# A change to a kernel

A Trainium2 kernel in raw Bass. Each change is traced through the code before it is run; then its result is given, and at the end why.

## The inputs

From the reference program:

~~~python
D_MODEL = 1024
BATCH = 1
SEQ = 256
DEPTH = 1
GRID_W = 64
HEAD_DIM = 64
NA_HEADS = 8
NA_WIN_H = 8
NA_WIN_W = 16
GQA_HEADS = 8
GQA_KV_HEADS = 2
Q_BLOCK = 128
ROPE_THETA = 10000.0
PEER_HEADS = 8
PEER_NKEYS = 128
PEER_EXPERTS = PEER_NKEYS * PEER_NKEYS
PEER_QDIM = 256
PEER_HALF = PEER_QDIM // 2
PEER_TOPK = 16
PEER_CHUNK = 128
EPS = 1e-6
NA_WIDTH = NA_HEADS * HEAD_DIM
GQA_Q_WIDTH = GQA_HEADS * HEAD_DIM
GQA_KV_WIDTH = GQA_KV_HEADS * HEAD_DIM
IN_SPLITS = (NA_WIDTH, NA_WIDTH, NA_WIDTH, GQA_Q_WIDTH, GQA_KV_WIDTH, GQA_KV_WIDTH, D_MODEL, D_MODEL)
IN_WIDTH = sum(IN_SPLITS)
IN_SPLIT_POINTS = tuple(int(p) for p in np.cumsum(IN_SPLITS)[:-1])
GDN_HEADS = 4
GDN_DK = 128
GDN_DV = 128
HG_HEADS = 4
HG_DK = 128
HG_DV = 128
GDN_QK = GDN_HEADS * GDN_DK
GDN_V = GDN_HEADS * GDN_DV
HG_K = HG_HEADS * HG_DK
HG_V = HG_HEADS * HG_DV
D_MIX = GDN_V + HG_V
D_IN = 2 * GDN_QK + 2 * GDN_V + 2 * GDN_HEADS + 2 * HG_K + 2 * HG_V
CONV_K = 4
CHUNK = 64
N_EXPERTS = 64
def setup_inputs(seed=0):
    out = dict(first_inputs(seed))
    for name, value in second_inputs(seed + 1).items():
        if name != "x":
            out[name + "_2"] = value
    return out
def setup_inputs(seed=0):
    import zlib
    import numpy as np
    out = dict(_drawn_inputs(seed))
    spreads = {}
    factors = {'norm1_w_2': 3.744,
     'gdn_norm_w_2': 34.458,
     'hg_lb_2': 8.0,
     'hg_norm_w_2': 28.356,
     'final_norm_w_2': 8.798,
     'norm2_w_2': 8.0,
     'router_bias_2': 7.302}
    for name, (base, spread) in spreads.items():
        noise = np.random.default_rng([zlib.crc32(name.encode()), seed]).standard_normal(out[name].shape)
        drawn = base * np.exp(spread * noise) if base else spread * noise
        out[name] = jnp.asarray(drawn.astype(out[name].dtype))
    for name, factor in factors.items():
        out[name] = (out[name] * factor).astype(out[name].dtype)
    return out
~~~

## The kernel

This version passes the check below. Parts that the changes do not touch are left out, as marked.

~~~python
from contextlib import ExitStack
import numpy as np
import concourse.bass as bass
from concourse import mybir
F32 = mybir.dt.float32
U32 = mybir.dt.uint32
ALU = mybir.AluOpType
ACT = mybir.ActivationFunctionType
AX = mybir.AxisListType.X
P = 128
SLOT = 2048
NS = 8
NEG = -1e30
# ... lines 14 to 20 stand in the diff
        ("rb", 64), ("fin", 1024)]
def offsets(spec):
    at, out = 0, {}
    for name, n in spec:
        out[name] = (at, n)
        at += n
    return out, at
CO, CN = offsets(CONSTS)
VO, VN = offsets(VECS)
RO, RN = offsets(ROWS)
class Lane:
    def __init__(self, sem, strict):
        self.sem, self.strict, self.n, self.items, self.seen = sem, strict, 0, [], {}
    def wait(self, *toks):
        for sem, value in toks:
            if self.seen.get(id(sem), 0) < value:
                self.items.append((sem, value, None))
                self.seen[id(sem)] = value
    def last(self):
        return (self.sem, self.n)
    def do(self, fn, *toks):
        if self.strict and self.n:
            self.wait(self.last())
        self.wait(*toks)
        self.n += 1
        self.items.append((self.sem, 1, fn))
        return (self.sem, self.n)
    def free(self, fn, *toks):
        self.wait(*toks)
        self.n += 1
        self.items.append((self.sem, 1, fn))
        return (self.sem, self.n)
    def quiet(self, fn, *toks):
        self.wait(*toks)
        self.items.append((None, 0, fn))
# ... lines 56 to 64 stand in the diff
            else:
                fn(eng).then_inc(sem, value)
class Banks:
    def __init__(self, ps, which, readers):
        self.ps, self.which, self.readers, self.at = ps, which, readers, 0
    def take(self, lane):
        b = self.which[self.at % len(self.which)]
        self.at += 1
        lane.wait(*self.readers.get(b, []))
        self.readers[b] = []
        return b, self.ps[:, b, :]
class Stream:
    def __init__(self, ring, sems):
        self.ring, self.sems, self.units = ring, sems, []
    def next(self, src):
        n = len(self.units)
        cols = src.shape[-1]
        slot = n % NS
        self.units.append([src, cols, None])
# ... lines 84 to 91 stand in the diff
            lane.dma(self.ring[:, slot * SLOT:slot * SLOT + cols], src, self.sems[slot])
class Arena:
    def __init__(self, t, size):
        self.t, self.size, self.at, self.top = t, size, 0, 0
    def __call__(self, *shape, parts=P):
        n = int(np.prod(shape))
        v = self.t[0:parts, self.at:self.at + n]
        self.at += n
        self.top = max(self.top, self.at)
        assert self.at <= self.size, (self.at, self.size)
        if len(shape) == 2:
            v = v.rearrange("p (a b) -> p a b", b=shape[1])
        elif len(shape) == 3:
            v = v.rearrange("p (a b c) -> p a b c", b=shape[1], c=shape[2])
        elif len(shape) == 4:
            v = v.rearrange("p (a b c d) -> p a b c d", b=shape[1], c=shape[2], d=shape[3])
        return v
def program(nc, I, out, dbg):
    ctx = ExitStack()
    with ctx:
        def sem(name):
            return ctx.enter_context(nc.semaphore(name))
        SIZE = 53200
# ... lines 115 to 120 stand in the diff
        A = Lane(sem("s_scalar"), True)
        G = Lane(sem("s_pool"), True)
# ... lines 123 to 129 stand in the diff
        HT = mem(8, 256)
        MOD = mem(6144)
        CST = mem(CN)
        VEC = mem(VN)
        SM = mem(256)
        base = mem.at
        def const(name):
            a, n = CO[name]
            return CST[:, a:a + n]
        def vec(name):
            a, n = VO[name]
            return VEC[:, a:a + n]
        ident, ones = const("ident"), const("ones")
        eps = const("eps")
        def row_load(name, dst, s, *toks):
            a, n = RO[name]
            A.dma(dst, I["rows"][0:1, a:a + n].to_broadcast([P, n]), s, *toks)
        A.dma(X, I["x"].rearrange("(t p) d -> p t d", p=P), s_x)
        A.dma(CST, I["consts"], s_const)
        A.dma(VEC, I["vecs"], s_vec)
        t_const, t_vec, t_x = (s_const, 16), (s_vec, 16), (s_x, 16)
        readers = {}
        rot = Banks(ps, list(range(8)), readers)
        def mm(o, lhsT, rhs, start, stop, *toks, inc=False):
            def fn(e):
                return e.matmul(o, lhsT, rhs, start=start, stop=stop)
            return T.free(fn, *toks) if inc else T.quiet(fn, *toks)
        def tr(o, in_, *toks, inc=False, n=P):
# ... lines 158 to 175 stand in the diff
            return A.do(lambda e: e.activation(o, a, f, bias=bias, scale=scale, accum_out=accum), *toks)
        def recip(o, a, *toks):
            return V.do(lambda e: e.reciprocal(o, a), *toks)
        def rsum(o, a, *toks):
            return V.do(lambda e: e.tensor_reduce(o, a, AX, ALU.add), *toks)
        def rmax(o, a, *toks):
            return V.do(lambda e: e.tensor_reduce(o, a, AX, ALU.max), *toks)
        def fence():
            toks = [x.last() for x in (T, V, A, G) if x.n]
            for x in (T, V, A, G):
                x.wait(*toks)
        def bc(a, shape):
            return a.to_broadcast(shape)
# ... lines 189 to 192 left out
        def turn(dst, src, evac, *toks):
            last = None
            for t in range(2):
                for q in range(2):
                    b, pb = rot.take(T)
                    for j in range(4):
                        c = 4 * q + j
                        tok = tr(pb[:, j * 128:(j + 1) * 128], src[:, t, c * 128:(c + 1) * 128], *toks, inc=j == 3)
                    last = evac(dst[:, 4 * q:4 * q + 4, t * 128:(t + 1) * 128],
                                pb.rearrange("p (j n) -> p j n", j=4), 4 * q, tok)
                    readers[b] = [last]
            return last
        def dump(name, ap_, *toks):
            if name in dbg:
# ... lines 207 to 209 left out
                for x in (T, V, A, G):
                    x.wait((s_dbg, 16 * dbg["n"]))
        mem.at = base
        SC = SM[:, 0:2]
        XN = mem(2, 1024)
        JK = mem(1024)
        T.wait(t_const)
        V.wait(t_const)
        A.wait(t_const)
# ... lines 219 to 222 left out
        def evac_n1(o, i, c, tok, g=n1):
            return tt(o, i, bc(g[:, c:c + 4].unsqueeze(2), [P, 4, 128]), ALU.mult, tok, t_vec)
        t_h = turn(HT, XN, evac_n1, tok)
        mem.at = base
        for x in (V, A, G, T):
            x.wait(T.last(), V.last(), A.last())
# ... lines 229 to 259 left out
        T.wait(t_h)
# ... lines 261 to 296 left out
        for t in range(2):
# ... lines 298 to 306 left out
            sin = const("sin")[:, t * 64:(t + 1) * 64].rearrange("p (a b c) -> p a b c", a=2, b=2)
            q4 = q.rearrange("p h (a b c) -> p h a b c", a=2, b=2)
            r4 = R1.rearrange("p h (a b c) -> p h a b c", a=2, b=2)
# ... lines 310 to 318 left out
            b2, pb2 = rot.take(T)
            for j in range(4):
                tr(pb[:, j * 128:(j + 1) * 128], R2[:, 2 * j:2 * j + 2, :].rearrange("p h d -> p (h d)"), tok)
            for j in range(2):
                t2 = tr(pb2[:, j * 128:(j + 1) * 128],
# ... lines 324 to 331 left out
        mem.at = mark2
# ... lines 333 to 344 left out
        def scores(i):
            kind, t, h = work[i]
            b, pb = rot6.take(T)
            lo = 64 * (h % 2)
# ... lines 349 to 356 left out
            if kind == 0:
                prev = [info[i - 2]["exp"]] if i >= 2 else []
# ... lines 359 to 362 left out
                src = s
            else:
                rmax(m, pb[:, 0:256], tok)
                src = pb[:, 0:256]
            tk = ts(m, m, -1.0, None, ALU.mult, None)
            prev = [info[i - 3]["tr"]] if i >= 3 else []
# ... lines 369 to 372 left out
        def turns(i):
# ... lines 374 to 377 left out
            prev = [info[i - 3]["pv"]] if i >= 3 else []
# ... lines 379 to 382 left out
        def values(i):
            kind, t, h = work[i]
# ... lines 385 to 392 left out
            if h == 7:
# ... lines 394 to 398 left out
                b, p2 = rot6.take(T)
# ... lines 400 to 403 left out
                V.wait(tok)
# ... lines 405 to 414 left out
        TM = mem(2, 512)
        for j in range(2):
            na, ua, ta = st.next(I["w_pa"][j])
            nb, ub, tb = st.next(I["w_pb"][j])
            for m in range(4):
# ... lines 420 to 426 left out
                t1 = TM[:, c % 2, :]
# ... lines 428 to 432 left out
        for j in range(4):
# ... lines 434 to 437 left out
            T.wait(t_mg)
# ... lines 439 to 441 left out
        mem.at = base
# ... lines 443 to 449 left out
        mem.at = base
        XN = mem(2, 1024)
        JK = mem(1024)
# ... lines 453 to 455 left out
        t_h = turn(HT, XN, lambda o, i, c, tok: evac_n1(o, i, c, tok, g=vec("n2")), tok)
        fence()
        mem.at = base
        SCR = mem(2, 16, 128)
# ... lines 460 to 472 left out
        s_sk = sem("s_sk")
        mem.at = mem_peer
# ... lines 475 to 477 left out
        for j in range(8):
            n, u, tok = st.next(I["w_q"][j])
            def cb(p, t, j=j):
                prev = [tq[j - 2]] if j >= 2 else []
# ... lines 482 to 493 left out
            V.wait(tk)
            for t_ in range(2):
                for p_ in range(2):
                    hp = 2 * j + p_
                    s, s2 = SCR[:, t_, hp, :], S2[:, 0:128]
# ... lines 499 to 501 left out
        iota = const("iota")
# ... lines 503 to 534 left out
        mem.at = mem_peer
# ... lines 536 to 540 left out
        T.wait(*[x for b in range(4) for x in readers.get(b, [])])
        g_pe, b_free, a_free = {}, {}, {}
        def build(half):
            for g in range(32):
                bo, ao = BO[:, g % 2, :, :], AO[:, g % 2, :, :]
                V.wait(*[b_free[k] for k in ((half, g - 2),) if k in b_free])
                if g < 2 and half:
                    V.wait(g_pe["last"])
# ... lines 549 to 564 left out
        acc = [ps[:, b, :] for b in range(4)]
        hid_last = []
        units = {}
# ... lines 568 to 622 left out
        mem.at = base
        SH1, SC1, G1, SH2, SC2, G2 = [MOD[:, i * 1024:(i + 1) * 1024] for i in range(6)]
        s_rw2 = sem("s_rw2")
        XN = mem(2, 1024)
        JK = mem(1024)
# ... lines 628 to 630 left out
        V.wait((s_rw2, 32))
# ... lines 632 to 641 left out
        def evac_plain(o, i, c, tok):
            return copy(o, i, tok)
        t_h = turn(HT, XN, evac_plain, tok)
        fence()
        mem.at = base
        GA = mem(2, 512)
        GB = mem(2, 512)
        IB = mem(2, 512)
        QB = mem(4, 256)
        KB = mem(4, 256)
        LF = mem(4, 256)
        QKV = mem(12, 256)
# ... lines 654 to 663 left out
        tk = tt(LBT[:, 4:8], lb[:, 4:8], LM, ALU.subtract)
        tk = act(LBT, LBT, ACT.Exp, tk)
# ... lines 666 to 671 left out
        for j in range(16):
            n, u, tok = st.next(I["w_in2"][j])
            if j < 6:
# ... lines 675 to 678 left out
                for c in (2 * j, 2 * j + 1):
# ... lines 680 to 684 left out
                    V.wait(A.last())
# ... lines 686 to 690 left out
            elif j < 10:
                def cb(p, t, j=j):
# ... lines 693 to 698 left out
                    A.wait(k)
# ... lines 700 to 711 left out
        b, pb = rot.take(T)
# ... lines 713 to 717 left out
        mem.at = mark3
# ... lines 719 to 724 left out
        tk = act(x1, pb[0:4, 256:512], ACT.Identity, bias=dt)
        readers[b] = [tk]
        act(TMP[0:4, 1, :], x1, ACT.Abs)
        act(TMP[0:4, 1, :], TMP[0:4, 1, :], ACT.Exp, scale=-1.0)
        tk = act(TMP[0:4, 1, :], TMP[0:4, 1, :], ACT.Ln, bias=const("one")[0:4, :])
# ... lines 730 to 745 left out
        tk = V.last()
        for w, (src, dst) in enumerate(((beta, BROW), (gl, GROW))):
# ... lines 748 to 755 left out
        b, pb = rot.take(T)
        for w, src in enumerate((beta, gl)):
# ... lines 758 to 761 left out
        readers[b] = [r]
        SQ = mem(8, 256)
        qk = QKV[:, 0:8, :]
        tk = act(SQ, qk, ACT.Square)
# ... lines 766 to 772 left out
        tk = ts(QKV[:, 0:4, :], QKV[:, 0:4, :], float(128) ** -0.5, None, ALU.mult, None)
        QN, KN = QKV[:, 0:4, :], QKV[:, 4:8, :]
        fence()
        mem.at = mark3 + 256 * 5 + 256 * 8
        KBT = mem(4, 256)
        tk = tt(KBT, KN, BROW, ALU.mult)
        EG = mem(4, 128)
        KPT = mem(4, 128)
        QDT = mem(4, 128)
# ... lines 782 to 784 left out
        VT = mem(2, 512)
        KTOK = mem(512)
        for q in range(3):
            b, pb = rot.take(T)
            for h in range(4):
                src = QKV[:, 8 + h, q * 128:(q + 1) * 128] if q < 2 else KN[:, h, 0:128]
# ... lines 791 to 797 left out
        tk = tt(TL, GROW[:, :, 127:128].rearrange("p a b -> p (a b)"), COL[:, 1, 0, :], ALU.subtract)
        tk = act(TL, TL, ACT.Exp, tk)
# ... lines 800 to 803 left out
        AT = mem(2, 4, 128)
        TT_ = mem(2, 4, 128)
        RT = mem(2, 4, 128)
        XX = mem(2, 4, 128)
        LMK = BROW.rearrange("p h n -> p (h n)").rearrange("p (t h n) -> p t h n", t=2, h=4)
        OA = QKV[:, 8:12, :].rearrange("p c n -> p (c n)").rearrange("p (t n) -> p t n", t=2)
        SS = TMP[:, 0:2, :].rearrange("p a n -> p (a n)")
# ... lines 811 to 826 left out
        for k in range(7):
            for t in range(2):
# ... lines 829 to 831 left out
                for h in range(4):
                    t1 = mm(pb[:, h * 128:(h + 1) * 128], LMK[:, t, h, :], TT_[:, t, h, :], True, True, tk, inc=h == 3)
# ... lines 834 to 836 left out
                b2, pb2 = rot.take(T)
                for h in range(4):
                    mm(pb[:, h * 128:(h + 1) * 128], RT[:, t, h, :], XX[:, t, h, :], True, True, r)
                    t1 = mm(pb2[:, h * 128:(h + 1) * 128], XX[:, t, h, :], RT[:, t, h, :], True, True, inc=h == 3)
# ... lines 841 to 844 left out
        VNEW = XX
        for t in range(2):
            s = slice(t * 128, (t + 1) * 128)
            if t:
                b, pb = rot.take(T)
                for h in range(4):
                    t1 = mm(pb[:, h * 128:(h + 1) * 128], KPT[:, h, :], SS[:, h * 128:(h + 1) * 128], True, True,
# ... lines 852 to 855 left out
            for h in range(4):
                t1 = mm(pb[:, h * 128:(h + 1) * 128], RT[:, t, h, :], VT[:, t, h * 128:(h + 1) * 128], True, True,
# ... lines 858 to 861 left out
            for h in range(4):
                o = pb[:, h * 128:(h + 1) * 128]
                t1 = mm(o, AT[:, t, h, :], VNEW[:, t, h, :], True, t == 0, r, inc=(t == 0 and h == 3))
                if t:
                    t1 = mm(o, QDT[:, h, :], SS[:, h * 128:(h + 1) * 128], False, True, inc=h == 3)
            r2 = copy(OA[:, t, :], pb, t1)
            readers[b] = [r2]
            if t == 0:
                b, pb = rot.take(T)
                for h in range(4):
                    t1 = mm(pb[:, h * 128:(h + 1) * 128], KTOK[:, h * 128:(h + 1) * 128], VNEW[:, 0, h, :], True, True,
# ... lines 873 to 877 left out
        mem.at = mark3 - 12 * 256
# ... lines 879 to 881 left out
        OA = OAK
        OB = mem(2, 512)
        AT = mem(2, 4, 128)
        D = mem(2, 4, 256)
        QE = mem(2, 4, 256)
        KE = mem(2, 4, 256)
        SS = mem(512)
        EB_ = mem(4, 256)
        KTOK = mem(512)
        for t in range(2):
            s = slice(t * 128, (t + 1) * 128)
            b, pb = rot.take(T)
            for h in range(4):
                t1 = mm(pb[:, h * 128:(h + 1) * 128], KB[:, h, s], QB[:, h, s], True, True, inc=h == 3)
# ... lines 896 to 900 left out
        for k in range(7):
            m = 1 << k
            nb = 1024 // (2 * m)
# ... lines 904 to 910 left out
            prev = [pe_lv[k - 2]] if k >= 2 else []
            t1 = tt(QE[:, k % 2, :, :], QB, Dk, ALU.mult, tk, *prev)
            t2 = tt(KE[:, k % 2, :, :], KB, Dk, ALU.mult, tk, *prev, L=G)
            V.wait(t2)
            for t in range(2):
                s = slice(t * 128, (t + 1) * 128)
                b, pb = rot.take(T)
                for h in range(4):
                    tk = mm(pb[:, h * 128:(h + 1) * 128], KE[:, k % 2, h, s], QE[:, k % 2, h, s], True, True,
                            t1, t2, inc=h == 3)
# ... lines 921 to 925 left out
        tk = act(EB_[:, :, 128:256], LF[:, :, 128:256], ACT.Exp, V.last())
        tk = tt(EB_[:, :, 128:256], EB_[:, :, 128:256], QB[:, :, 128:256], ALU.mult, tk)
        tk = tt(EB_[:, :, 0:128], bc(LF[:, :, 127:128], [P, 4, 128]), LF[:, :, 0:128], ALU.subtract)
        tk = act(EB_[:, :, 0:128], EB_[:, :, 0:128], ACT.Exp, tk)
        tk = tt(EB_[:, :, 0:128], EB_[:, :, 0:128], KB[:, :, 0:128], ALU.mult, tk)
        b, pb = rot.take(T)
        for h in range(4):
            t1 = tr(pb[:, h * 128:(h + 1) * 128], EB_[:, h, 0:128], tk, inc=h == 3)
        r = copy(KTOK, pb, t1)
        readers[b] = [r]
        b, pb = rot.take(T)
        for h in range(4):
            t1 = mm(pb[:, h * 128:(h + 1) * 128], KTOK[:, h * 128:(h + 1) * 128], IB[:, 0, h * 128:(h + 1) * 128],
                    True, True, r, inc=h == 3)
        t_ss = copy(SS, pb, t1)
        readers[b] = [t_ss]
        for t in range(2):
            b, pb = rot.take(T)
            for h in range(4):
                o = pb[:, h * 128:(h + 1) * 128]
                t1 = mm(o, AT[:, t, h, :], IB[:, t, h * 128:(h + 1) * 128], True, t == 0, t_ss,
                        inc=(t == 0 and h == 3))
                if t:
                    t1 = mm(o, EB_[:, h, 128:256], SS[:, h * 128:(h + 1) * 128], False, True, inc=h == 3)
            r2 = copy(OB[:, t, :], pb, t1)
# ... lines 951 to 953 left out
        mem.at = mark3 - 12 * 256 + 2048
        ON = mem(2, 1024)
        RWG = mem(640)
        JK = mem(512)
        s_rw3 = sem("s_rw3")
        row_load("gdn", RWG[:, 0:128], s_rw3)
        row_load("hg", RWG[:, 128:640], s_rw3)
        V.wait((s_rw3, 32))
        s4 = SM[:, 172:176]
        for t in range(2):
# ... lines 964 to 976 left out
            stt(ob, ob, s4[:, 0:1], RWG[:, 128:640], ALU.mult, ALU.mult)
            tok = tt(ON[:, t, 512:1024], ob, GB[:, t, :], ALU.mult)
        t_h = turn(HT, ON, evac_plain, tok)
        T.wait(t_h)
        MT = mem(2, 2, 256)
        for j in range(4):
            n, u, tok = st.next(I["w_out2"][j])
            def cb(p, t, j=j):
                c = slice(j * 256, (j + 1) * 256)
                m = MT[:, j % 2, :, :]
                r = tt(m, p, bc(G1[:, c].unsqueeze(1), [P, 2, 256]), ALU.mult, t)
                tt(X[:, :, c], X[:, :, c], m, ALU.add)
                return r
# ... lines 990 to 996 stand in the diff
        s_rw4 = sem("s_rw4")
        row_load("n2b", RWM[:, 0:1024], s_rw4)
        row_load("rb", RWM[:, 1024:1088], s_rw4)
        V.wait((s_rw4, 32))
        ts(JK, SC2, 1.0, None, ALU.add, None)
        tt(RWM[:, 0:1024], RWM[:, 0:1024], JK, ALU.mult)
# ... lines 1003 to 1010 stand in the diff
        SEL = mem(2, 64)
        GS = mem(8, 8)
        GV = mem(8)
        V8 = mem(8)
        I8 = mem(8).bitcast(U32)
        F8 = mem(8)
        OH = mem(8, 64)
        GM = mem(8)
# ... lines 1019 to 1024 stand in the diff
            for k in range(8):
                tk = mm(pb[:, 0:64], HT[:, k, t * 128:(t + 1) * 128], wr[:, k, :], k == 0, k == 7, inc=k == 7)
            sc, se = SCO[:, t, :], SEL[:, t, :]
            tk = act(sc, pb[:, 0:64], ACT.Sigmoid, tk)
            readers[b] = [tk]
            tt(se, sc, RWM[:, 1024:1088], ALU.add, tk)
            for g in range(8):
                V.free(lambda e, g=g, se=se: e.max(out=GS[:, g, :], in_=se[:, 8 * g:8 * g + 8]), V.last())
            tt(GV, GS[:, :, 0:1].rearrange("p a b -> p (a b)"), GS[:, :, 1:2].rearrange("p a b -> p (a b)"), ALU.add)
            V.do(lambda e: e.max(out=V8, in_=GV))
            V.do(lambda e: e.max_index(out=I8, in_max=V8, in_values=GV))
            copy(F8, I8)
            o4 = OH[:, 0:4, 0:8]
            tt(o4, bc(iota[:, 0:8].unsqueeze(1), [P, 4, 8]), bc(F8[:, 0:4].unsqueeze(2), [P, 4, 8]), ALU.is_equal)
            rsum(GM, o4.rearrange("p k e -> p e k"))
            ts(GM, GM, 1.0, -NEG, ALU.subtract, ALU.mult)
            e3 = EM.rearrange("p (g e) -> p g e", g=8)
            tt(e3, se.rearrange("p (g e) -> p g e", g=8), bc(GM.unsqueeze(2), [P, 8, 8]), ALU.add)
            V.do(lambda e: e.max(out=V8, in_=EM))
            V.do(lambda e: e.max_index(out=I8, in_max=V8, in_values=EM))
# ... lines 1045 to 1050 stand in the diff
            tk = ts(GT[:, t, :], EM, z1, 2.5, ALU.mult, ALU.mult)
            b, pb = rot.take(T)
# ... lines 1053 to 1141 stand in the diff
            S.emit(eng)
        @block.scalar
        def _(eng):
            A.emit(eng)
        @block.vector
        def _(eng):
            V.emit(eng)
        @block.tensor
        def _(eng):
            T.emit(eng)
        @block.gpsimd
        def _(eng):
            G.emit(eng)
def top16(V, s, s2, v0, v1, i0, i1):
    n = s.shape[-1]
    s2 = s2[:, 0:n]
# ... lines 1158 to 1162 left out
def constants():
    c = np.zeros((P, CN), np.float32)
    def put(name, v):
        a, n = CO[name]
        c[:v.shape[0], a:a + n] = v.reshape(v.shape[0], n)
# ... lines 1168 to 1175 left out
    put("level", np.stack(lv, 1))
    sel = np.zeros((4, 4, P))
    for h in range(4):
        sel[h, h] = 1
    put("sel", sel)
    inv = np.float32(10000.0) ** (-np.arange(16, dtype=np.float32) / np.float32(16))
    tok = np.arange(256)
    ar = (tok // 64).astype(np.float32)[:, None] * inv[None]
    ac = (tok % 64).astype(np.float32)[:, None] * inv[None]
    cos = np.concatenate([np.cos(ar), np.cos(ar), np.cos(ac), np.cos(ac)], 1)
    sin = np.concatenate([-np.sin(ar), np.sin(ar), -np.sin(ac), np.sin(ac)], 1)
    put("cos", cos.reshape(2, P, 64).transpose(1, 0, 2))
    put("sin", sin.reshape(2, P, 64).transpose(1, 0, 2))
# ... lines 1189 to 1194 stand in the diff
    return np.ascontiguousarray(w.reshape(K // P, P, N // n, n).transpose(2, 1, 0, 3)).reshape(N // n, P, K // P * n)
def chunks(v):
    return v.reshape(-1, P).T
def layout(x):
    d = {"x": x["x"][0], "consts": constants()}
    v = np.zeros((P, VN), np.float32)
    def put(name, a):
        o, n = VO[name]
        v[:a.shape[0], o:o + n] = a.reshape(a.shape[0], n)
    put("n1", chunks(x["norm1_g"][0]))
    put("n2", chunks(x["norm2_g"][0]))
    put("c", chunks(x["c_2"][0]))
    put("conv", x["conv_w_2"][0].reshape(4, 12, P).transpose(2, 1, 0))
# ... lines 1208 to 1224 left out
    d["na_bias"] = np.ascontiguousarray(bias.reshape(2, P, 8, 256).transpose(1, 0, 2, 3))
    d["w_in"] = columns(x["w_in"][0], 256)
    d["w_pa"] = columns(x["w_proj_a"][0], 512)
    d["w_pb"] = columns(x["w_proj_b"][0], 512)
    d["w_out"] = columns(x["w_out"][0], 256)
    d["w_q"] = columns(x["peer_w_q"][0], 256)
    d["subkeys"] = np.ascontiguousarray(x["peer_sub_keys"][0].transpose(3, 0, 1, 2)).reshape(P, 2048)
    u = x["peer_u"][0].reshape(P, P, 8, P).transpose(0, 3, 2, 1).reshape(P, P, 1024)
    d["peer"] = np.concatenate([u, x["peer_v"][0].reshape(P, P, 1024)], 2)
    d["b_ada"] = x["b_ada_2"]
    d["w_ada"] = np.ascontiguousarray(x["w_ada_2"][0].reshape(8, P, 3, 2048).transpose(0, 2, 1, 3))
# ... lines 1236 to 1246 stand in the diff
    import numpy as _np
    import concourse.bacc as _bacc
    from concourse import mybir as _mybir
    from concourse.bass_utils import run_bass_kernel_spmd as _run
    nc = _bacc.Bacc("TRN2", target_bir_lowering=False, num_devices=1)
    arrays, I = {}, {}
    for name, a in layout({k: _np.asarray(v) for k, v in inputs.items()}).items():
        a = _np.ascontiguousarray(a)
        arrays[f"in_{name}"] = a
        I[name] = nc.dram_tensor(f"in_{name}", a.shape, _mybir.dt.from_np(a.dtype), kind="ExternalInput").ap()
    out = nc.dram_tensor("out_0", (256, 1024), _mybir.dt.float32, kind="ExternalOutput").ap()
    program(nc, I, out, {})
    r = _run(nc, [arrays], core_ids=[0])
    return r.results[0]["out_0"].reshape(1, 256, 1024)
~~~

## The check

Each version is built for the chip and then run in the instruction-level simulator with its race detector on. The run must end, and the outputs must be finite and agree with the reference within bounds. A version can fail by a data race, a semaphore race, a deadlock, NaN or inf, wrong values, a read of memory that it has not written, or a refusal by the build. The simulator fills memory that was never written with NaN and refuses most reads of bytes that still belong to an earlier tile. The race detector takes semaphore waits and drains, with what follows from them, as order. Queue order serves between TensorE's matmuls and transposes, except in the row-tile case below; on another engine it does not order a compute instruction's write after an earlier compute instruction's read, whatever the distance. It also counts as data races, when nothing orders them, two engines on one PSUM bank and 32-partition quadrant, reads included; two matmuls from different row tiles of one tiling mode into one bank and quadrant; and two Pool instructions in which different Q7 cores both read or both write the same 16 partitions, the cores being counted from each operand's start partition. A wait on an engine's compute instruction covers its earlier compute instructions. Most reads of SBUF or PSUM bytes last written under another tensor's name are refused, padding included.

## Change 1, to the kernel above

~~~diff
--- before.py
+++ after.py
@@ -14,7 +14,7 @@
 LOW = -3e38
 EPS = 1e-6
 CONSTS = [("ident", 128), ("ones", 128), ("triu", 128), ("level", 7 * 128), ("sel", 4 * 128), ("cos", 128),
-          ("sin", 128), ("iota", 128), ("eps", 1), ("one", 1)]
+          ("sin", 128), ("iota", 128), ("eps", 1), ("one", 1), ("strict", 128), ("tok", 2)]
 VECS = [("n1", 8), ("n2", 8), ("c", 8), ("conv", 48), ("lb", 8), ("w8", 64), ("router", 512), ("alog", 1),
         ("dt", 1)]
 ROWS = [("qn", 64), ("kn", 64), ("nf", 1024), ("n1b", 1024), ("gdn", 128), ("hg", 512), ("n2b", 1024),
@@ -56,9 +56,21 @@
     def dma(self, out, in_, sem, *toks):
         self.wait(*toks)
         self.items.append((sem, 16, lambda e: e.dma_start(out, in_)))
-    def emit(self, eng):
-        for sem, value, fn in self.items:
-            if fn is None:
+    def fork(self, sem):
+        side = Lane(sem, self.strict)
+        side.seen = dict(self.seen)
+        return side
+    def choose(self, flag, zero, other):
+        self.items.append(("branch", flag, (zero.items, other.items)))
+    def emit(self, eng, items=None):
+        for sem, value, fn in self.items if items is None else items:
+            if sem == "branch":
+                word = eng.value_load(value, min_val=0, max_val=1)
+                with eng.If(word == 0):
+                    self.emit(eng, fn[0])
+                with eng.Else():
+                    self.emit(eng, fn[1])
+            elif fn is None:
                 eng.wait_ge(sem, value)
             elif sem is None:
                 fn(eng)
@@ -84,8 +96,9 @@
         return n, self.ring[:, slot * SLOT:slot * SLOT + cols], (self.sems[slot], 16 * (n // NS + 1))
     def done(self, n, *toks):
         self.units[n][2] = toks
-    def queue(self, lane):
-        for n, (src, cols, _) in enumerate(self.units):
+    def queue(self, lane, lo, hi):
+        for n in range(lo, hi):
+            src, cols, _ = self.units[n]
             slot = n % NS
             if n >= NS:
                 lane.wait(*self.units[n - NS][2])
@@ -115,6 +128,8 @@
         big = ctx.enter_context(nc.sbuf_tensor("big", [P, SIZE], F32))
         ps = ctx.enter_context(nc.psum_tensor("ps", [P, 8, 512], F32))
         gscratch = nc.dram_tensor("gscratch", [64, 256], F32, kind="Internal").ap()
+        hs = nc.dram_tensor("hscratch", [256, 1024], F32, kind="Internal").ap()
+        ys = nc.dram_tensor("yscratch", [2048, 1024], F32, kind="Internal").ap()
         mem = Arena(big, SIZE)
         T = Lane(sem("s_tensor"), False)
         V = Lane(sem("s_vector"), True)
@@ -123,7 +138,7 @@
         S = Lane(sem("s_sync"), False)
         s_const, s_x, s_vec, s_bias, s_rows = sem("s_const"), sem("s_x"), sem("s_vec"), sem("s_bias"), sem("s_rows")
         s_b, s_gst, s_out, s_dbg = sem("s_b"), sem("s_gst"), sem("s_out"), sem("s_dbg")
-        s_gb = [sem(f"s_gb{i}") for i in range(2)]
+        s_hst = sem("s_hst")
         ring = mem(NS * SLOT)
         st = Stream(ring, [sem(f"s_ring{i}") for i in range(NS)])
         X = mem(2, 1024)
@@ -158,18 +173,18 @@
             def fn(e):
                 return e.transpose(o, in_, ident[0:n, 0:n])
             return T.free(fn, *toks) if inc else T.quiet(fn, *toks)
-        def tt(o, a, b, op, *toks, L=V):
-            return L.do(lambda e: e.tensor_tensor(o, a, b, op), *toks)
-        def ts(o, a, s1, s2, op0, op1, *toks, L=V):
+        def tt(o, a, b, op, *toks, L=None):
+            return (L or V).do(lambda e: e.tensor_tensor(o, a, b, op), *toks)
+        def ts(o, a, s1, s2, op0, op1, *toks):
             if op1 is None:
-                return L.do(lambda e: e.tensor_scalar(o, a, s1, None, op0), *toks)
-            return L.do(lambda e: e.tensor_scalar(o, a, s1, s2, op0, op1), *toks)
+                return V.do(lambda e: e.tensor_scalar(o, a, s1, None, op0), *toks)
+            return V.do(lambda e: e.tensor_scalar(o, a, s1, s2, op0, op1), *toks)
         def stt(o, a, s, b, op0, op1, *toks):
             return V.do(lambda e: e.scalar_tensor_tensor(out=o, in0=a, scalar=s, in1=b, op0=op0, op1=op1), *toks)
-        def copy(o, a, *toks, L=V):
+        def copy(o, a, *toks, L=None):
             if L is A:
                 return A.do(lambda e: e.activation(o, a, ACT.Copy), *toks)
-            return L.do(lambda e: e.tensor_copy(o, a), *toks)
+            return (L or V).do(lambda e: e.tensor_copy(o, a), *toks)
         def act(o, a, f, *toks, bias=0.0, scale=1.0, accum=None):
             if accum is None:
                 return A.do(lambda e: e.activation(o, a, f, bias=bias, scale=scale), *toks)
@@ -990,7 +1005,176 @@
             st.done(n, toks_(u, tok, 8, HT, cb))
         dump("xc", X, V.last())
         fence()
+        def by_slots():
+            XG = mem(4, 1024)
+            XT = mem(2, 8, 128)
+            SL = mem(2, 256)
+            HD = mem(2, 256)
+            HX = mem(2, 2, 128)
+            YB = mem(3, 1024)
+            gate = LIST
+            rots = Banks(ps, list(range(8)), readers)
+            s_g = [sem(f"s_gather{i}") for i in range(4)]
+            s_s = [sem(f"s_scatter{i}") for i in range(3)]
+            t0 = V.do(lambda e: e.memset(XG, 0.0))
+            got, xt, hx, t_tr, t_up, t_hd, t_ht, t_dn = {}, {}, {}, {}, {}, {}, {}, {}
+            def gather(e_):
+                G.wait(t0, *([t_tr[e_ - 4]] if e_ >= 4 else []))
+                G.items.append((s_g[e_ % 4], 16, lambda e: e.indirect_dma_start(
+                    XG[:, e_ % 4, :], None, hs, bass.IndirectOffsetOnAxis(ap=GI[:, e_:e_ + 1], axis=0),
+                    bounds_check=255, oob_is_err=False)))
+            def turn_in(e_):
+                b1, p1 = rots.take(T)
+                b2, p2 = rots.take(T)
+                for k in range(8):
+                    o = (p1 if k < 4 else p2)[:, (k % 4) * 128:(k % 4 + 1) * 128]
+                    t1 = tr(o, XG[:, e_ % 4, k * 128:(k + 1) * 128], (s_g[e_ % 4], 16 * (e_ // 4 + 1)), inc=k % 4 == 3)
+                    if k == 3:
+                        th = t1
+                t_tr[e_] = t1
+                prev = [t_up[e_ - 2]] if e_ >= 2 else []
+                ra = copy(XT[:, e_ % 2, 0:4, :], p1.rearrange("p (k n) -> p k n", k=4), th, *prev, L=A)
+                rv = copy(XT[:, e_ % 2, 4:8, :], p2.rearrange("p (k n) -> p k n", k=4), t1, *prev)
+                readers[b1], readers[b2] = [ra], [rv]
+                xt[e_] = (ra, rv)
+            def up(e_):
+                b, pb = rots.take(T)
+                for q in range(2):
+                    n, u, tok = st.next(I["wgu"][e_, q])
+                    w = u.rearrange("p (k n) -> p k n", k=4)
+                    for k in range(4):
+                        t1 = mm(pb, XT[:, e_ % 2, 4 * q + k, :], w[:, k, :], q == 0 and k == 0, q == 1 and k == 3, tok,
+                                *xt[e_], inc=k == 3)
+                    st.done(n, t1)
+                t_up[e_] = t1
+                prev = [t_hd[e_ - 2]] if e_ >= 2 else []
+                r = act(SL[:, e_ % 2, :], pb[:, 0:256], ACT.Silu, t1, *prev)
+                prev = [t_ht[e_ - 2]] if e_ >= 2 else []
+                r = stt(HD[:, e_ % 2, :], SL[:, e_ % 2, :], gate[:, e_, 2:3], pb[:, 256:512], ALU.mult, ALU.mult, r,
+                        *prev)
+                readers[b] = [r]
+                t_hd[e_] = r
+            def turn_hidden(e_):
+                b, pb = rots.take(T)
+                for k in range(2):
+                    t1 = tr(pb[:, k * 128:(k + 1) * 128], HD[:, e_ % 2, k * 128:(k + 1) * 128], t_hd[e_], inc=k == 1)
+                t_ht[e_] = t1
+                prev = [t_dn[e_ - 2]] if e_ >= 2 else []
+                r = copy(HX[:, e_ % 2, :, :], pb[:, 0:256].rearrange("p (k n) -> p k n", k=2), t1, *prev, L=A)
+                readers[b] = [r]
+                hx[e_] = r
+            def down(e_):
+                n, u, tok = st.next(I["wd"][e_])
+                w = u.rearrange("p (k n) -> p k n", k=2)
+                outs_ = []
+                for c in range(2):
+                    b, pb = rots.take(T)
+                    for k in range(2):
+                        t1 = mm(pb, HX[:, e_ % 2, k, :], w[:, k, c * 512:(c + 1) * 512], k == 0, k == 1, tok, hx[e_],
+                                inc=k == 1)
+                    prev = [(s_s[e_ % 3], 16 * (e_ // 3))] if e_ >= 3 else []
+                    r = copy(YB[:, e_ % 3, c * 512:(c + 1) * 512], pb, t1, *prev, L=V if c else A)
+                    readers[b] = [r]
+                    outs_.append(r)
+                t_dn[e_] = t1
+                st.done(n, t1)
+                G.wait(*outs_)
+                G.items.append((s_s[e_ % 3], 16, lambda e: e.indirect_dma_start(
+                    ys, bass.IndirectOffsetOnAxis(ap=SI[:, e_:e_ + 1], axis=0), YB[:, e_ % 3, :], None,
+                    bounds_check=2047, oob_is_err=False)))
+            for e_ in range(3):
+                gather(e_)
+            turn_in(0)
+            for i in range(65):
+                if i < 64:
+                    up(i)
+                if i >= 1:
+                    turn_hidden(i - 1)
+                if i + 1 < 64:
+                    if i + 3 < 64:
+                        gather(i + 3)
+                    turn_in(i + 1)
+                if i >= 1:
+                    down(i - 1)
+            mem.at = mem_ways
+            YL = mem(4, 2, 1024)
+            s_y = [sem(f"s_y{i}") for i in range(4)]
+            for x in (A, V):
+                x.wait(*[(s_s[i], 16 * len(range(i, 64, 3))) for i in range(3)], T.last(), A.last(), V.last())
+            yv = ys.rearrange("(t p k) d -> k p t d", p=P, k=8)
+            yt = {}
+            for k in range(8):
+                A.dma(YL[:, k % 4, :, :], yv[k], s_y[k % 4], *([yt[k - 4]] if k >= 4 else []))
+                tok = (s_y[k % 4], 16 * (k // 4 + 1))
+                yt[k] = copy(ROUT, YL[:, 0, :, :], tok) if k == 0 else tt(ROUT, ROUT, YL[:, k % 4, :, :], ALU.add, tok)
+        def densely():
+            GX = mem(2, 4, 256)
+            SL = mem(2, 2, 256)
+            HD = mem(2, 2, 256)
+            EG_ = 4
+            rotm = Banks(ps, [4, 5, 6, 7], readers)
+            s_gb = [sem(f"s_gb{i}") for i in range(2)]
+            last_use = {}
+            t_hd = {}
+            t_dn = {}
+            def up(e_):
+                (na, ua, ta), (nb, ub, tb) = st.next(I["wgu"][e_, 0]), st.next(I["wgu"][e_, 1])
+                if e_ % EG_ == 0:
+                    q = e_ // EG_
+                    src = gscratch[e_:e_ + EG_, :].unsqueeze(0).to_broadcast([P, EG_, 256])
+                    G.dma(GX[:, q % 2, :, :], src, s_gb[q % 2], *([last_use[q - 2]] if q >= 2 else []))
+                wa, wb = [u.rearrange("p (k n) -> p k n", k=4) for u in (ua, ub)]
+                pbs = []
+                for g in range(2):
+                    b, pb = rotm.take(T)
+                    for m in range(2):
+                        for k in range(8):
+                            w = wa if k < 4 else wb
+                            t1 = mm(pb[:, m * 256:(m + 1) * 256], w[:, k % 4, (2 * g + m) * 128:(2 * g + m + 1) * 128],
+                                    HT[:, k, :], k == 0, k == 7, ta, tb, inc=(m == 1 and k == 7))
+                    pbs.append((b, pb, t1))
+                st.done(na, t1)
+                st.done(nb, t1)
+                (bg, pg, t1), (bu, pu, t2) = pbs
+                sl, hd = SL[:, e_ % 2, :, :], HD[:, e_ % 2, :, :]
+                prev = [t_hd[e_ - 2]] if e_ >= 2 else []
+                r = act(sl, pg.rearrange("p (m n) -> p m n", m=2), ACT.Silu, t1, *prev)
+                readers[bg] = [r]
+                prev = [t_dn[e_ - 2]] if e_ >= 2 else []
+                r = tt(hd, sl, pu.rearrange("p (m n) -> p m n", m=2), ALU.mult, r, t2, *prev)
+                readers[bu] = [r]
+                q = e_ // EG_
+                r = tt(hd, hd, bc(GX[:, q % 2, e_ % EG_, :].unsqueeze(1), [P, 2, 256]), ALU.mult,
+                       (s_gb[q % 2], 16 * (q // 2 + 1)))
+                last_use[q] = r
+                t_hd[e_] = r
+            def down(e_):
+                nd, ud, td = st.next(I["wd"][e_])
+                w = ud.rearrange("p (k n) -> p k n", k=2)
+                hd = HD[:, e_ % 2, :, :]
+                for t in range(2):
+                    for c in range(2):
+                        for k in range(2):
+                            t1 = mm(acc[2 * t + c], hd[:, k, t * 128:(t + 1) * 128], w[:, k, c * 512:(c + 1) * 512],
+                                    e_ == 0 and k == 0, e_ == 63 and k == 1, td, t_hd[e_],
+                                    inc=(t == 1 and c == 1 and k == 1))
+                st.done(nd, t1)
+                t_dn[e_] = t1
+            for e_ in range(65):
+                if e_ < 64:
+                    up(e_)
+                if e_ >= 1:
+                    down(e_ - 1)
+            for t in range(2):
+                for c in range(2):
+                    copy(ROUT[:, t, c * 512:(c + 1) * 512], acc[2 * t + c], T.last())
         mem.at = base
+        LIST = mem(64, 4)
+        GI = mem(64).bitcast(U32)
+        SI = mem(64).bitcast(U32)
+        FLAG = mem(1)
+        FLI = mem(1).bitcast(mybir.dt.int32)
+        mem_branch = mem.at
         XN = mem(2, 1024)
         RWM = mem(1024 + 64)
         JK = mem(1024)
@@ -1003,8 +1187,8 @@
         for t in range(2):
             rstd(SC[:, t:t + 1], X[:, t, :], 1024, JK, V.last())
             stt(XN[:, t, :], X[:, t, :], SC[:, t:t + 1], RWM[:, 0:1024], ALU.mult, ALU.mult)
-            tok = tt(XN[:, t, :], XN[:, t, :], SH2, ALU.add)
-        t_h = turn(HT, XN, evac_plain, tok)
+            tok_xn = tt(XN[:, t, :], XN[:, t, :], SH2, ALU.add)
+        t_h = turn(HT, XN, evac_plain, tok_xn)
         T.wait(t_h)
         wr = vec("router").rearrange("p (k n) -> p k n", k=8)
         SCO = mem(2, 64)
@@ -1019,6 +1203,12 @@
         EM = mem(64)
         GT = mem(2, 64)
         GTT = mem(256)
+        MS, RK, PM = mem(2, 64), mem(2, 64), mem(2, 64)
+        RH = mem(2, 64, 4)
+        PH = mem(8, 128)
+        INV = mem(64)
+        SHS = mem(2, 256)
+        SHH = mem(2, 256)
         z1 = SM[:, 176:177]
         for t in range(2):
             b, pb = rot.take(T)
@@ -1045,6 +1235,7 @@
             copy(F8, I8)
             tt(OH, bc(iota[:, 0:64].unsqueeze(1), [P, 8, 64]), bc(F8.unsqueeze(2), [P, 8, 64]), ALU.is_equal)
             rsum(EM, OH.rearrange("p k e -> p e k"))
+            copy(MS[:, t, :], EM)
             tt(EM, EM, sc, ALU.mult)
             rsum(z1, EM)
             recip(z1, z1)
@@ -1053,89 +1244,124 @@
             tk = tr(pb[0:64, 0:128], GT[:, t, :], tk, inc=True)
             t_gt = copy(GTT[0:64, t * 128:(t + 1) * 128], pb[0:64, 0:128], tk)
             readers[b] = [t_gt]
-        G.dma(gscratch, GTT[0:64, :], s_gst, t_gt)
         dump("gt", GT, t_gt)
+        A.dma(gscratch, GTT[0:64, :], s_gst, t_gt)
+        A.dma(hs.rearrange("(t p) d -> p t d", p=P), XN, s_hst, tok_xn)
+        TOK, strict = const("tok"), const("strict")
+        for t in range(2):
+            V.do(lambda e, t=t: e.tensor_tensor_scan(RK[:, t, :], ones[:, 0:64], MS[:, t, :], 0.0, ALU.mult, ALU.add))
+            tt(RK[:, t, :], RK[:, t, :], MS[:, t, :], ALU.subtract)
+            tok8 = SM[:, 177:178]
+            ts(tok8, TOK[:, t:t + 1], 8.0, None, ALU.mult, None)
+            r4 = RH[:, t, :, :]
+            tt(r4[:, :, 0:1], bc(TOK[:, t:t + 1].unsqueeze(1), [P, 64, 1]), bc(ones[:, 0:1].unsqueeze(1), [P, 64, 1]),
+               ALU.mult)
+            ts(r4[:, :, 1:2], RK[:, t, :].unsqueeze(2), tok8, None, ALU.add, None)
+            copy(r4[:, :, 2:3], GT[:, t, :].unsqueeze(2))
+            tk = copy(r4[:, :, 3:4], bc(ones[:, 0:1].unsqueeze(1), [P, 64, 1]))
+        b, pb = rot.take(T)
+        mm(pb[:, 0:64], strict, MS[:, 0, :], True, True, tk)
+        mm(pb[:, 64:128], ones, MS[:, 0, :], True, False)
+        mm(pb[:, 64:128], strict, MS[:, 1, :], False, True)
+        mm(pb[:, 128:192], ones, MS[:, 0, :], True, False)
+        t1 = mm(pb[:, 128:192], ones, MS[:, 1, :], False, True, inc=True)
+        rmax(FLAG, pb[:, 128:192], t1)
+        ts(FLAG, FLAG, 128.5, None, ALU.is_gt, None)
+        t_flag = copy(FLI, FLAG)
+        ts(PM, pb[:, 0:128].rearrange("p (t e) -> p t e", t=2), 1.0, None, ALU.add, None)
+        tk = V.last()
+        readers[b] = [tk]
+        tt(PM, PM, MS, ALU.mult)
+        ts(PM, PM, -1.0, None, ALU.add, None)
+        bl, pl = rot.take(T)
+        ph = []
+        for e_ in range(64):
+            for t in range(2):
+                n = 2 * e_ + t
+                d = PH[:, n % 8, :]
+                prev = [ph[n - 8]] if n >= 8 else []
+                tk = V.free(lambda e, d=d, t=t, e_=e_: e.tensor_scalar(d, iota, PM[:, t, e_:e_ + 1], None,
+                                                                       ALU.is_equal), V.last(), *prev)
+                t1 = mm(pl[:, 4 * e_:4 * e_ + 4], d, RH[:, t, e_, :], t == 0, t == 1, tk, inc=True)
+                ph.append(t1)
+        r = copy(LIST, pl[:, 0:256].rearrange("p (e w) -> p e w", w=4), t1)
+        readers[bl] = [r]
+        ts(INV.unsqueeze(2), LIST[:, :, 3:4], -4096.0, 4096.0, ALU.mult, ALU.add)
+        tt(GI.unsqueeze(2), LIST[:, :, 0:1], INV.unsqueeze(2), ALU.add)
+        t_list = tt(SI.unsqueeze(2), LIST[:, :, 1:2], INV.unsqueeze(2), ALU.add)
+        wgu = [st.next(I["wsgu"][i]) for i in range(2)]
+        nd, ud, td = st.next(I["wsd"])
+        pbs = []
+        for m in range(4):
+            if m % 2 == 0:
+                b, pb = rot.take(T)
+                pbs.append((b, pb))
+            for k in range(8):
+                w = wgu[k // 4][1].rearrange("p (k n) -> p k n", k=4)
+                t1 = mm(pb[:, (m % 2) * 256:(m % 2 + 1) * 256], w[:, k % 4, m * 128:(m + 1) * 128], HT[:, k, :],
+                        k == 0, k == 7, wgu[k // 4][2], inc=(m % 2 == 1 and k == 7))
+        st.done(wgu[0][0], t1)
+        st.done(wgu[1][0], t1)
+        r = act(SHS, pbs[0][1].rearrange("p (m n) -> p m n", m=2), ACT.Silu, t1)
+        readers[pbs[0][0]] = [r]
+        r = tt(SHH, SHS, pbs[1][1].rearrange("p (m n) -> p m n", m=2), ALU.mult, r)
+        readers[pbs[1][0]] = [r]
+        w = ud.rearrange("p (k n) -> p k n", k=2)
+        for t in range(2):
+            for c in range(2):
+                b, pb = rot.take(T)
+                for k in range(2):
+                    t1 = mm(pb, SHH[:, k, t * 128:(t + 1) * 128], w[:, k, c * 512:(c + 1) * 512], k == 0, k == 1,
+                            td, r, inc=k == 1)
+                s_ = slice(c * 512, (c + 1) * 512)
+                r2 = tt(JK[:, s_], pb, G2[:, s_], ALU.mult, t1)
+                readers[b] = [r2]
+                tt(X[:, t, s_], X[:, t, s_], JK[:, s_], ALU.add)
+        st.done(nd, t1)
+        A.wait((s_hst, 16), (s_gst, 16))
         fence()
-        mem.at = base
-        GX = mem(2, 4, 256)
-        SL = mem(2, 2, 256)
-        HD = mem(2, 2, 256)
-        EG_ = 4
-        G.wait((s_gst, 16))
-        rotm = Banks(ps, [4, 5, 6, 7], readers)
-        T.wait(*[x for b in range(4) for x in readers.get(b, [])])
-        last_use = {}
-        t_hd = {}
-        t_dn = {}
-        downs = {}
-        def up(e_):
-            wg, wu, wd = (I["wg"][e_], I["wu"][e_], I["wd"][e_]) if e_ < 64 else (I["wsg"], I["wsu"], I["wsd"])
-            ng, ug, tg = st.next(wg)
-            nu, uu, tu = st.next(wu)
-            nd, ud, td = st.next(wd)
-            downs[e_] = (nd, ud, td)
-            if e_ < 64 and e_ % EG_ == 0:
-                q = e_ // EG_
-                src = gscratch[e_:e_ + EG_, :].unsqueeze(0).to_broadcast([P, EG_, 256])
-                G.dma(GX[:, q % 2, :, :], src, s_gb[q % 2], *([last_use[q - 2]] if q >= 2 else []))
-            pbs = []
-            for n, u, tk in ((ng, ug, tg), (nu, uu, tu)):
-                w = u.rearrange("p (k n) -> p k n", k=8)
-                b, pb = rotm.take(T)
-                for m in range(2):
-                    for k in range(8):
-                        t1 = mm(pb[:, m * 256:(m + 1) * 256], w[:, k, m * 128:(m + 1) * 128], HT[:, k, :],
-                                k == 0, k == 7, tk, inc=(m == 1 and k == 7))
-                st.done(n, t1)
-                pbs.append((b, pb, t1))
-            (bg, pg, t1), (bu, pu, t2) = pbs
-            sl, hd = SL[:, e_ % 2, :, :], HD[:, e_ % 2, :, :]
-            prev = [t_hd[e_ - 2]] if e_ >= 2 else []
-            r = act(sl, pg.rearrange("p (m n) -> p m n", m=2), ACT.Silu, t1, *prev)
-            readers[bg] = [r]
-            prev = [t_dn[e_ - 2]] if e_ >= 2 else []
-            r = tt(hd, sl, pu.rearrange("p (m n) -> p m n", m=2), ALU.mult, r, t2, *prev)
-            readers[bu] = [r]
-            if e_ < 64:
-                q = e_ // EG_
-                r = tt(hd, hd, bc(GX[:, q % 2, e_ % EG_, :].unsqueeze(1), [P, 2, 256]), ALU.mult,
-                       (s_gb[q % 2], 16 * (q // 2 + 1)))
-                last_use[q] = r
-            t_hd[e_] = r
-        def down(e_):
-            nd, ud, td = downs[e_]
-            w = ud.rearrange("p (k n) -> p k n", k=2)
-            hd = HD[:, e_ % 2, :, :]
-            for t in range(2):
-                for c in range(2):
-                    for k in range(2):
-                        t1 = mm(acc[2 * t + c], hd[:, k, t * 128:(t + 1) * 128], w[:, k, c * 512:(c + 1) * 512],
-                                e_ == 0 and k == 0, e_ == 64 and k == 1, td, t_hd[e_],
-                                inc=(t == 1 and c == 1 and k == 1))
-            st.done(nd, t1)
-            t_dn[e_] = t1
-        for e_ in range(66):
-            if e_ < 65:
-                up(e_)
-            if e_ >= 1:
-                down(e_ - 1)
-        fence()
-        mem.at = base
+        for x in (T, V, G):
+            x.wait((s_hst, 16), (s_gst, 16), V.last(), T.last(), A.last())
+        n0 = len(st.units)
+        mem.at = mem_branch
+        ROUT = mem(2, 1024)
+        mem_ways = mem.at
+        main, before = (T, V, A, G, S), list(st.units)
+        sides = {}
+        for way in ("slots", "dense"):
+            T, V, A, G, S = [x.fork(sem(f"s_{way}_{n}")) for x, n in zip(main, "TVAGS")]
+            st.units = list(before)
+            readers.clear()
+            mem.at = mem_ways
+            if way == "slots":
+                by_slots()
+            else:
+                densely()
+            toks = [x.last() for x in (T, V, A) if x.n]
+            for x in (T, V, A, G):
+                x.wait(*toks)
+            st.queue(S, n0 + NS, len(st.units))
+            S.wait(*toks)
+            sides[way] = (T, V, A, G, S)
+        T, V, A, G, S = main
+        st.queue(S, 0, n0 + NS)
+        for x, a_, b_ in zip(main, sides["slots"], sides["dense"]):
+            x.wait(t_flag)
+            x.choose(FLI[0:1, 0:1], a_, b_)
+        readers.clear()
+        mem.at = mem_ways
         XM = mem(2, 1024)
         RWF = mem(1024)
         JK = mem(1024)
         s_rw5 = sem("s_rw5")
         row_load("fin", RWF, s_rw5)
         for t in range(2):
-            for c in range(2):
-                s = slice(c * 512, (c + 1) * 512)
-                tt(XM[:, t, s], acc[2 * t + c], G2[:, s], ALU.mult, T.last())
+            tt(XM[:, t, :], ROUT[:, t, :], G2, ALU.mult)
             tk = tt(X[:, t, :], X[:, t, :], XM[:, t, :], ALU.add)
             rstd(SC[:, t:t + 1], X[:, t, :], 1024, JK, tk)
             tk = stt(XM[:, t, :], X[:, t, :], SC[:, t:t + 1], RWF, ALU.mult, ALU.mult, (s_rw5, 16))
         A.dma(out.rearrange("(t p) d -> p t d", p=P), XM, s_out, tk)
         A.wait((s_out, 16))
-        st.queue(S)
         block = ctx.enter_context(nc.Block())
         @block.sync
         def _(eng):
@@ -1189,6 +1415,8 @@
     put("iota", np.tile(np.arange(P, dtype=np.float32), (P, 1)))
     put("eps", np.full((P, 1), EPS))
     put("one", np.ones((P, 1)))
+    put("strict", (t > s).astype(np.float32))
+    put("tok", np.arange(256, dtype=np.float32).reshape(2, P).T)
     return c
 def columns(w, n):
     K, N = w.shape
@@ -1236,11 +1464,11 @@
     w = x["w_in_2"][0]
     d["w_in2"] = columns(np.concatenate([w[:, :2048], w[:, 2056:]], 1), 256)
     d["w_out2"] = columns(x["w_out_2"][0], 256)
-    for n, k in (("wg", "w_gate_2"), ("wu", "w_up_2")):
-        d[n] = np.ascontiguousarray(x[k][0].reshape(64, 8, P, 256).transpose(0, 2, 1, 3)).reshape(64, P, 2048)
+    gu = np.concatenate([x["w_gate_2"][0], x["w_up_2"][0]], 2)
+    d["wgu"] = np.ascontiguousarray(gu.reshape(64, 2, 4, P, 512).transpose(0, 1, 3, 2, 4)).reshape(64, 2, P, 2048)
+    gu = np.concatenate([x["ws_gate_2"][0], x["ws_up_2"][0]], 1)
+    d["wsgu"] = np.ascontiguousarray(gu.reshape(2, 4, P, 512).transpose(0, 2, 1, 3)).reshape(2, P, 2048)
     d["wd"] = np.ascontiguousarray(x["w_down_2"][0].reshape(64, 2, P, 1024).transpose(0, 2, 1, 3)).reshape(64, P, 2048)
-    d["wsg"] = columns(x["ws_gate_2"][0], 256)[0]
-    d["wsu"] = columns(x["ws_up_2"][0], 256)[0]
     d["wsd"] = columns(x["ws_down_2"][0], 1024)[0]
     return d
 def kernel(**inputs):
~~~

### Trace

1. The diff, hunk by hunk:
   - CONSTS gains "strict" (128) and "tok" (2).
   - Lane gains `fork`, `choose` and a branching `emit`. `Stream.queue` takes a range.
   - DRAM scratch `hs` [256,1024] and `ys` [2048,1024]. `s_hst` is new, and `s_gb` moves.
   - `tt`/`copy` take `L=None`, resolved at call time.
   - `by_slots` (gather, two products, scatter, eight-way sum) and `densely` (the old loop).
   - LIST, GI, SI, FLAG and FLI sit at `base`. Router extras are MS, RK, PM, RH, PH and INV, with the shared expert inline through SHS and SHH.
   - Two side programs, a choice on FLI, and a tail that reads ROUT.
   - Constants and weights: `wgu`, `wsgu` repacked.

2. Space. The printed allocations up to `base` are ring 16384, X 2048, HT 2048, MOD 6144, CST 2308 (was 2178), VEC 658 and SM 256, which makes 29846 words. The 386 list words put `mem_branch` at 30232. ROUT moves `mem_ways` to 32280. The slots way adds 4096+2048+512+512+512+3072 = 10752, reaching 43032 of 53200. YL ends at 40472. Earlier phases shift by 130 words. The GDN phase has tiles in left-out lines, so its total cannot be formed.

3. Do closures see the forked lanes? `T, V, A, G, S = [x.fork(...)]` rebinds names in `program`, and `mm`, `act` and `stt` read them when called. A default `L=V` would have frozen the main lane; `(L or V)` removes that. Main lanes are restored before the tail, and `emit` runs last. Gather and scatter lambdas capture `e_` as a function argument, so each call has its own value.

4. Does each fork start ordered after main work? A fork has n=0 and waits for nothing on its first op. Before it stand `A.wait((s_hst, 16), (s_gst, 16))`, a fence, and the same DMA waits on T, V and G. XN and GTT, which DMAs read, therefore lie free before ROUT or XG overwrites them. All PSUM readers are past too, so `readers.clear()` loses nothing.

5. Weight ring. Main S queues units 0..n0+7, using the dense list for both ways. Are the first eight equal? Slots: i=0 takes wgu[0,0], wgu[0,1]; i=1 takes wgu[1,0], wgu[1,1], wd[0]; i=2 takes wgu[2,0], wgu[2,1], wd[1]. Dense: up(0), up(1), down(0), up(2), down(1) give the same eight. Units n0..n0+7 wait on main tokens of n0-8..n0-1, and side units from n0+8 wait on side tokens. S reaches the flag wait without needing any branch work. Only one branch increments each ring semaphore, so `16 * (n // NS + 1)` holds.

6. Router lists. MS copies the top-8 one-hot sum before EM is multiplied. The scan gives inclusive counts; subtracting MS leaves ranks 0..7. The three column groups in `pb` run one after another. A later start clears bits and not data, as the Trainium skill's PSUM page says, so columns 0:64 survive the start on 64:128. `strict` as lhsT gives an exclusive prefix if s is the row; s and t are set in left-out lines. PM = (pos+1)*MS-1 is -1 for unselected tokens, which no iota value matches.

7. PH loop, n=0..127, slot n%8. For n=8, V waits `ph[0]`, the matmul that read slot 0; for n=127 it waits `ph[119]`. Each `V.free` also waits V.last(). In `pl`, expert e's pair has t=0 start and t=1 accumulate before the next start. At e=63 the columns are 252:256. LIST is copied after the last t1. An empty slot has count 0, so INV = 4096; GI then exceeds 255 and SI exceeds 2047, and both are skipped.

8. FLI. rmax over total counts, `is_gt 128.5`, then an int32 copy gives 0 or 1, the same on all partitions. Every lane waits `t_flag` before `value_load`, and nothing rewrites FLI. `If(word == 0)` selects slots, which is right when no expert exceeds 128. The exact form of `eng.If`/`eng.Else` cannot be settled from the printed lines.

9. Shared expert. `wsgu` lays q,p,k,n out with gate at m=0,1 and up at m=2,3. The two banks are read only after the last t1. `tt(SHH, SHS, PSUM)` has one PSUM input. The down product waits `td` and `r`. Each `pb` is released by r2, JK is serial on V, and X gains G2*shared. Later ROUT is multiplied by G2, so the sum is complete.

10. Slots gather. gather(0..2), then gather(3) at i=0; gather(4) at i=1 waits t_tr[0], the transposes that read slot 0. For e=4 T waits s_g[0]>=32; for e=63 it waits s_g[3]>=256. One DMA per semaphore is in flight. Are skipped rows NaN? `e.memset(XG, 0.0)` precedes every gather through t0, and later stale rows are finite tokens; gate 0 and a skipped scatter discard them.

11. Buffers at e=30. XT[0] waits t_up[28]; SL waits t_hd[28]; HD waits t_ht[28]; HX waits t_dn[28]; YB[0] waits s_s[0]>=160, that is scatters 0,3,..,27, ten of them. In `up`, A reads columns 0:256 of the bank, then V reads 256:512 after `r`, so the two readers do not collide. p1 goes to A and p2 to V in different banks. A steady iteration takes six banks out of eight, and each retake waits its reader.

12. Does the slot order cycle? T at i=1: up(1), turn_hidden(0), turn_in(2), down(0). G: gather(4), scatter(0). gather(4) needs only turn_in(0); scatter(0) needs down(0)'s copies; turn_in(2) needs gather(2), already issued. At i=64: turn_hidden(63), down(63). No wait points forward.

13. Scatter rows. RH column 1 is 8*token+rank, token = 128t+p. Each token has eight distinct ranks, so 2048 different rows are written once. `"(t p k) d -> k p t d"` reads row 1024t+8p+k, the same number. Are two scatters in flight a race? G does not wait scatter e before e+1, but their row sets are disjoint. A detector taking all of `ys` for each scatter would object; the printed lines do not show its granularity. A and V wait 22, 21 and 21 completions (352, 336, 336) before reading.

14. YL overlays XG, XT and others after T, A, V and scatter waits. DMA k=4 waits yt[0]. ROUT is copied at k=0 and added to seven times, all on V.

15. Dense. acc banks 0-3 start at e=0,k=0, and work banks are 4-7. GX[q%2] waits last_use[q-2]. SL and HD keep their waits. `wgu` halves give k<4 and k>=4. The old wait on banks 0-3 is gone, yet the fence covers it. ROUT is copied after T.last().

16. Tail. Each side ends with T, V, A and G waiting the others' last tokens. XM overlays YL or GX, already read by V. RWF's DMA is on A, which has waited too. The V tail reads ROUT after V's own last side token.

17. No fault follows from the printed lines. The riskiest new access is the read of `ys` after 64 overlapping scatters; `x.wait(*[(s_s[i], 16 * len(range(i, 64, 3))) ...` closes it, and distinct 8*token+rank rows separate the scatters. What is left uncertain is scatter granularity in the race detector, the branch builder and unseen space peaks. The forecast is a pass.

Verdict before the run: it passes the check (chance of passing: 73 in 100).

### Result

The version passed the check.

## Why change 1 passed

A near version deadlocked:

~~~text
DeadlockException: Deadlock detected!
simulate(): machine quiescent with 6 timeline(s) still parked — deadlock:
  Core 0: PE waits for SP, SP waits for PE.
  The program has branches, so an instruction said to be still to come may never run.
  Core 0: PE is stuck at I-13176 (EventSemaphore, just before kernel.py:170): s_ring0 (Sem115) is 432 and must be >= 448. SP I-488 (DMACopy, kernel.py:58) would add 16, but comes 1 instruction after I-487, where SP is stuck; 45 more instructions would add to it.
[cut]
~~~

From that version to this one:

~~~diff
--- before.py
+++ after.py
@@ -1339,5 +1339,5 @@
                 densely()
             toks = [x.last() for x in (T, V, A) if x.n]
-            for x in (T, V, A, G, S):
+            for x in (T, V, A, G):
                 x.wait(*toks)
             st.queue(S, n0 + NS, len(st.units))
~~~

The weakest place is the end of each side program. `toks` holds the last T, V and A tokens of that way. In the passing code `for x in (T, V, A, G):` leaves S out. S first gets `st.queue(S, n0 + NS, len(st.units))` and only then `S.wait(*toks)`. The deciding rule is in the code: a lane runs its items in order, so a wait placed before the loads holds back every load.

The near version had S in that loop. The branch's remaining weight loads then stood behind a wait for the branch's last product, and that product needs those weights. The message fits. PE lacks `s_ring0` 448 (it is 432), and SP `I-488`, which would add 16, comes after `I-487`, where SP is stuck.

The counts fit too. Each way uses 64 × 3 = 192 units, main S loads the first 8, and 184 / 8 = 23 remain per slot. Two ways give 46: `I-488` plus the 45 more.

Main S can load through unit n0+7 because those loads wait only on `done` tokens of earlier main units. The flag is therefore reachable.

The trace in hindsight. The forecast was right. Step 5 decided the weight ring: the same eight first units in both ways, and no branch work needed before S reaches the flag. It did not ask where the side S waits for `toks`. Step 12 looked for a cycle on T and G only, and step 16 listed T, V, A and G without S's final wait, so the line the near version broke was never tested. Step 17 ranked the `ys` scatters as riskiest instead. Steps 2, 6 and 8 rested partly on left-out lines or an unprinted builder. The pass settles, for the simulator, the doubts on scatter granularity, the branch form and space; the overlapping scatters on a chip are not run.

To carry over. When a change forks queues into branches with a closing wait on the compute engines, check on the loading queue that every load those engines need precedes that wait.
